# A change to a kernel

A Trainium2 kernel in Tile for eight cores. Each change is traced through the code before it is run; then its result is given, and at the end why.

## The inputs

From the reference program:

~~~python
D_MODEL = 1024
BATCH = 1
SEQ = 256
DEPTH = 2
HEAD_DIM = 64
EPS = 1e-6
WIN_Q_HEADS = 6
WIN_KV_HEADS = 2
WIN_GROUP = WIN_Q_HEADS // WIN_KV_HEADS
WINDOW = 128
WIN_BLOCK = WINDOW
DIFF_HEADS = 4
DIFF_QK_DIM = HEAD_DIM // 2
DIFF_V_DIM = HEAD_DIM
Q_BLOCK = 128
DN_HEADS = 6
DN_DK = HEAD_DIM
DN_DV = HEAD_DIM
DN_CHUNK = 64
CONV_W = 5
WIN_WIDTH = WIN_Q_HEADS * HEAD_DIM
DIFF_WIDTH = DIFF_HEADS * DIFF_V_DIM
DN_WIDTH = DN_HEADS * DN_DV
MIX_WIDTH = WIN_WIDTH + DIFF_WIDTH + DN_WIDTH
IN_SPLITS = (
    WIN_Q_HEADS * HEAD_DIM,
    WIN_KV_HEADS * HEAD_DIM,
    WIN_KV_HEADS * HEAD_DIM,
    DIFF_HEADS * 2 * DIFF_QK_DIM,
    DIFF_HEADS * 2 * DIFF_QK_DIM,
    DIFF_HEADS * DIFF_V_DIM,
    DN_HEADS * (2 * DN_DK + DN_DV),
    DN_HEADS * DN_DV,
    2 * DN_HEADS,
    2 * DN_HEADS,
)
MIX_IN = sum(IN_SPLITS)
D_FF = 2752
kernel_name = 'hybrid_parallel_head_encoder'
~~~

The reference program's inputs, by name, type and shape, before any split over the cores:

~~~text
x: bfloat16 [1, 256, 1024]
ln_ffn1: bfloat16 [2, 1024]
ffn1_w_in: bfloat16 [2, 1024, 5504]
ffn1_w_out: bfloat16 [2, 2752, 1024]
ln_mix: bfloat16 [2, 1024]
w_mix_in: bfloat16 [2, 1024, 2968]
conv_w: bfloat16 [2, 5, 1152]
sink_logits: bfloat16 [2, 6]
diff_lambda: bfloat16 [2, 4, 32]
diff_norm_g: bfloat16 [2, 64]
dn_A_log: bfloat16 [2, 2, 6]
dn_dt_bias: bfloat16 [2, 2, 6]
dn_norm_g: bfloat16 [2, 64]
w_mix_out: bfloat16 [2, 1024, 1024]
ln_ffn2: bfloat16 [2, 1024]
ffn2_w_in: bfloat16 [2, 1024, 5504]
ffn2_w_out: bfloat16 [2, 2752, 1024]
ln_final: bfloat16 [1024]
~~~

## The kernel

This version passes the check below. Parts that the changes do not touch are left out, as marked.

~~~python
import math
import numpy as np
import concourse.bass as bass
from concourse import mybir
ALU = mybir.AluOpType
AF = mybir.ActivationFunctionType
AX = mybir.AxisListType
BF = mybir.dt.bfloat16
F32 = mybir.dt.float32
F16 = mybir.dt.float16
G = [list(range(8))]
EIGHT = ("core_a", "core_b", "hbm")
NEG = -1.0e30
EPS = 1e-6
HC = (115, 115, 114)
WMC = 644
# ... lines 17 to 23 left out
def _tables():
    p = np.arange(128)
    ur = np.zeros((128, 2, 2, 3, 128), np.float32)
    mk = np.zeros((128, 2, 3, 128), np.float32)
    for d in range(2):
        w = d
        for t in range(2):
            for s, it in enumerate((w, 1 - w, 1 - w)):
                l = t * 128 + p[:, None]
                i = it * 128 + p[None, :]
                ur[:, d, t, s, :] = (l <= i) if d == 0 else (l >= i)
        for s in (0, 2):
            bad = (p[None, :] < p[:, None]) if d == 0 else (p[None, :] > p[:, None])
            mk[:, d, s, :] = np.where(bad, NEG, 0.0)
    lv = np.zeros((128, 2, 7, 128), np.float32)
    for l in range(7):
        bj, bi = p[:, None] >> l, p[None, :] >> l
        lv[:, 0, l, :] = (bi & 1 == 1) & (bj == bi - 1)
        lv[:, 1, l, :] = (bj & 1 == 1) & (bi == bj - 1)
# ... lines 43 to 45 left out
    wm = np.where(nd < -128, NEG, 0.0).astype(np.float32)
    per = np.zeros((8, 8), np.float32)
    for r in range(8):
        per[r, 0] = 2.0 ** (-8.0 * (r % 6 + 1) / 6)
        per[r, 1] = 2.0 ** (-8.0 * (r // 2 + 1) / 4)
        per[r, 2] = 1.0 if r % 2 == 0 else 0.0
        per[r, 3] = 1.0 if r % 2 == 1 else 0.0
    bo = np.zeros((128, 128), np.float32)
    bo[:64, :64] = 1
    bo[64:, 64:] = 1
    return ur, mk, lv, nd, wm, per, bo
def kernel(tc, ins, outs):
    nc = tc.nc
    V, S, PE, P, SY = nc.vector, nc.scalar, nc.tensor, nc.gpsimd, nc.sync
# ... lines 60 to 62 left out
    def table(name, arr):
        arr = arr.reshape(arr.shape[0], -1)
# ... lines 65 to 69 left out
    t_ur = table("t_ur", ur_np.astype(b16))
    t_mk = table("t_mk", mk_np.astype(b16))
    t_lv = table("t_lv", lv_np.astype(b16))
    t_nd = table("t_nd", nd_np.astype(b16))
    t_wm = table("t_wm", wm_np.astype(b16))
    t_per = table("t_per", per_np)
    t_bo = table("t_bo", bo_np.astype(b16))
    NOSYNC = mybir.DependencyInfo(mybir.DependencyClass.Sync, mybir.DependencyReason.DATA)
    with (
        tc.sbuf_pool(name="cst", bufs=1) as cst,
# ... lines 80 to 84 left out
    ):
        S.preload_act_table_set("natural_log_exp_and_others")
        pid = SY.snap(SY.partition_id())
        hd = SY.snap(pid % 6)
        dh = SY.snap(pid // 2)
        def bank():
            return psp.tile([128, 512], F32, name="bank")
        x = ins["x"]
        xt = [cst.tile([128, 1024], BF, name=f"xt{h}") for h in range(2)]
        for h in range(2):
# ... lines 95 to 104 stand in the diff
            w = ins[f"{name}_w_in"]
            for k in range(2):
                for c in range(0, 8, 4):
                    i = SY.dma_start(
                        out=t[:, c : c + 4, k * 344 : (k + 1) * 344],
                        in_=w[l, c * 128 : (c + 4) * 128, bass.ds(pid * 344 + k * 2752, 344)].rearrange(
                            "(c p) f -> p c f", p=128
                        ),
                    )
                    if dep is not None:
                        tc.add_manual_dep(i.ins, dep.ins.name, NOSYNC, reason="pace")
            wi[name, l] = t
        def load_wo(name, l, dep=None):
            t = wts.tile([115, 8, 3, 128], BF, name=f"wo_{name}")
            w = ins[f"{name}_w_out"][l].rearrange("(r h) f -> r h f", r=8)
            ii = []
            ii.append(SY.dma_start(out=t[0:114].rearrange("p r c f -> p r (c f)"),
                                   in_=w[:, 0:342, :].rearrange("r (p c) f -> p r (c f)", c=3)))
            ii.append(SY.dma_start(out=t[114:115, :, 0:2, :].rearrange("p r c f -> p r (c f)"),
                                   in_=w[:, 342:344, :].rearrange("r (p c) f -> p r (c f)", c=2)))
            if dep is not None:
                for i in ii:
                    tc.add_manual_dep(i.ins, dep.ins.name, NOSYNC, reason="pace")
            wo[name, l] = t
        wmraw = {}
        wm = {}
        wpk = {}
        def load_wm(l, dep=None):
            t = w1p.tile([128, 2968], BF, name="wmraw")
            i = SY.dma_start(out=t[:], in_=ins["w_mix_in"][l])
            if dep is not None:
                tc.add_manual_dep(i.ins, dep.ins.name, NOSYNC, reason="pace")
            wmraw[l] = t
        def pack_wm(l, engs):
            pk = w1p.tile([128, 8, WMC], BF, name="wpk")
            src = wmraw[l]
            n = [0]
            def cp(o, i):
                e = engs[n[0] % len(engs)]
                n[0] += 1
                (e.copy if e is S else e.tensor_copy)(o, i)
            def six(off, base, w=64):
                cp(pk[:, 0:6, off : off + w], src[:, base : base + 6 * w].rearrange("p (r c) -> p r c", c=w))
                cp(pk[:, 6:8, off : off + w], src[:, base : base + 2 * w].rearrange("p (r c) -> p r c", c=w))
            def kv(off, base):
                for a, b, s in ((0, 3, 0), (3, 6, 1), (6, 8, 0)):
                    cp(pk[:, a:b, off : off + 64],
                       src[:, base + 64 * s : base + 64 * s + 64].unsqueeze(1).broadcast_to([128, b - a, 64]))
            def pair(off, base):
                cp(pk[:, :, off : off + 64].rearrange("p (a b) c -> p a b c", b=2),
                   src[:, base : base + 256].rearrange("p (a c) -> p a c", c=64).unsqueeze(2).broadcast_to([128, 4, 2, 64]))
            six(0, 1408)
            six(64, 1792)
            six(128, 2176)
            six(192, 2560)
            six(256, 0)
            pair(320, 640)
            kv(384, 384)
            pair(448, 896)
            kv(512, 512)
            pair(576, 1152)
            for j, base in enumerate((2944, 2950, 2956, 2962)):
                for a, b, s in ((0, 6, 0), (6, 8, 0)):
                    V.tensor_scalar(out=pk[:, a:b, 640 + j], in0=src[:, base : base + b - a], scalar1=-1.0 if j < 2 else 1.0,
                                    scalar2=None, op0=ALU.mult)
            wpk[l] = pk
        wmo = {}
        def load_wmo(l, dep=None):
            a = wts.tile([128, 6, 128], BF, name=f"wmoa{l}")
            b = wts.tile([64, 4, 128], BF, name=f"wmob{l}")
            w = ins["w_mix_out"][l]
            ii = [
                SY.dma_start(out=a[0:64], in_=w[0:384].rearrange("(r p) f -> p r f", p=64)),
                SY.dma_start(out=a[64:128], in_=w[640:1024].rearrange("(r p) f -> p r f", p=64)),
                SY.dma_start(out=b[:], in_=w[384:640].rearrange("(r p) f -> p r f", p=64)),
            ]
            if dep is not None:
                for i in ii:
# ... lines 183 to 255 stand in the diff
            S.activation(sm[:, 8:10], sm[:, 8:10], AF.Exp)
            V.tensor_tensor(out=sm[:, 7:8], in0=sm[:, 9:10], in1=sm[:, 8:9], op=ALU.subtract)
            V.tensor_scalar(out=sm[:, 7:8], in0=sm[:, 7:8], scalar1=-lam_init, scalar2=None, op0=ALU.add)
            d["sm"] = sm
            prm[l] = d
# ... lines 261 to 271 stand in the diff
        V.memset(oneb[:], 1.0)
        epsc = cst.tile([128, 1], F32, name="epsc")
        V.memset(epsc[:], EPS)
        qkb = cst.tile([128, 1], F32, name="qkb")
        V.memset(qkb[0:64, :], math.log(0.125))
        V.memset(qkb[64:128, :], 0.0)
        wbias = cst.tile([128, 2, 256], F32, name="wbias")
        dbias = cst.tile([128, 256], F32, name="dbias")
        ra, rx, rs, ro, rd, rxt = {}, {}, {}, {}, {}, {}
        bufs = []
        for h in range(2):
            t = rcv.tile([115, 8, 3, 128], BF, name=f"ra{h}")
            bufs += [t[:]]
            for l in range(2):
                for n in ("ffn1", "ffn2"):
                    ra[n, l, h] = t
        for l in range(2):
            for ni, n in enumerate(("mix", "ffn2", "nxt")):
                for h in range(2):
                    if n == "nxt" and l == 1:
                        rx[n, l, h] = rcv.tile([128, 8, 130], BF, name=f"rx_{n}{l}{h}")
                        bufs += [rx[n, l, h][:]]
                        continue
                    par = (3 * l + ni) % 2
                    if (par, h) not in rxt:
                        rxt[par, h] = rcv.tile([128, 8, 128], BF, name=f"rx{par}{h}")
                        bufs += [rxt[par, h][:]]
                    rx[n, l, h] = rxt[par, h]
# ... lines 300 to 305 left out
            wm[l] = rcv.tile([128, 8, WMC], BF, name=f"wm{l}")
            bufs += [rd[l][:], wm[l][:]]
        nsem = 50
        with tc.collective(replica_groups=G, shared_outs=bufs, sems=nsem) as cc:
            sem_i = [0]
            def send(dst, src, repeat=None, rearrange=None):
                s = cc.sems[sem_i[0]]
                sem_i[0] += 1
                kw = dict(repeat=repeat) if repeat else dict(rearrange=rearrange)
# ... lines 315 to 320 stand in the diff
                    b = bank()
                    for c in range(4):
                        PE.matmul(b[:, c * 128 : (c + 1) * 128], lhsT=xt[h][:, (4 * q + c) * 128 : (4 * q + c + 1) * 128],
                                  rhs=idb[:], start=True, stop=True)
                    V.tensor_tensor(out=xg0[h][:, 4 * q : 4 * q + 4, :], in0=b[:].rearrange("p (c t) -> p c t", c=4),
                                    in1=g0[:, 4 * q : 4 * q + 4].unsqueeze(2).broadcast_to([128, 4, 128]), op=ALU.mult)
                junk = w1p.tile([128, 1024], BF, name="sw")
                ssc = cst.tile([128, 1], F32, name=f"ssc{h}")
                S.activation(junk[:], xt[h][:], AF.Square, accum_out=ssc[:])
                dg = cst.tile([128, 128], F32, name=f"dg{h}")
                V.tensor_scalar(out=dg[:], in0=idf[:], scalar1=ssc[:], scalar2=None, op0=ALU.mult)
                b = bank()
                PE.matmul(b[:, 0:128], lhsT=onef[:], rhs=dg[:], start=True, stop=True)
                r = wk.tile([128, 128], F32, name="rstd")
                S.activation(r[:], b[:, 0:128], AF.Ln, scale=1.0 / 1024, bias=epsc[:])
                S.activation(r[:], r[:], AF.Exp, scale=-0.5)
# ... lines 337 to 356 stand in the diff
                r = wk.tile([128, 128], F32, name="rstd")
                S.activation(r[:], b[:, 0:128], AF.Ln, scale=1.0 / 1024, bias=epsc[:])
                S.activation(r[:], r[:], AF.Exp, scale=-0.5)
                return r
            def silu(dst, src, shape, tag):
                p_, f_ = shape
                c = wk.tile([128, f_], F32, name=f"sc{tag}")
                e = wk.tile([128, f_], F32, name=f"se{tag}")
                V.tensor_scalar(out=c[0:p_, :], in0=src, scalar1=-80.0, scalar2=None, op0=ALU.max)
                S.activation(e[0:p_, :], c[0:p_, :], AF.Exp, scale=-1.0)
                S.activation(e[0:p_, :], e[0:p_, :], AF.Ln, bias=1.0)
                S.activation(e[0:p_, :], e[0:p_, :], AF.Exp, scale=-1.0)
# ... lines 369 to 375 stand in the diff
                sq = wk.tile([128, 128], BF, name="sq")
                S.activation(sq[:], xres[h][:], AF.Square)
                b2 = bank()
                PE.matmul(b2[0:1, 0:128], lhsT=oneb[:, 0:1], rhs=sq[:], start=True, stop=True)
                s1 = wk.tile([1, 128], F32, name="s1")
# ... lines 381 to 388 stand in the diff
                    act = wk.tile([115, 3, 128], BF, name="act")
                    for grp in ((0, 1), (2,)):
                        n = len(grp)
                        m = HC[grp[0]]
                        b = bank()
                        bv = b[:].rearrange("p (c g t) -> p c g t", c=2, g=2)
                        for ci, c in enumerate(grp):
# ... lines 396 to 402 left out
                        V.tensor_tensor(out=tv[0:m], in0=b[0:m, 0 : 256 * n].rearrange("p (c t) -> p c t", t=128),
                                        in1=rstds[h][0:m].unsqueeze(1).broadcast_to([m, 2 * n, 128]), op=ALU.mult)
                        e = wk.tile([115, n, 128], F32, name=f"ge{n}")
                        V.tensor_scalar(out=e[0:m], in0=tv[0:m, 0::2, :], scalar1=-80.0, scalar2=None, op0=ALU.max)
                        S.activation(e[0:m], e[0:m], AF.Exp, scale=-1.0)
                        S.activation(e[0:m], e[0:m], AF.Ln, bias=1.0)
                        S.activation(e[0:m], e[0:m], AF.Exp, scale=-1.0)
                        V.tensor_tensor(out=tv[0:m, 0::2, :], in0=tv[0:m, 0::2, :], in1=tv[0:m, 1::2, :], op=ALU.mult)
# ... lines 411 to 416 stand in the diff
                    seq = [(c, r) for c in range(3) for r in range(8)]
                    for j, (c, r) in enumerate(seq):
                        a, ww = ra[name, l, h][0 : HC[c], r, c, :], wt[0 : HC[c], r, c, :]
                        PE.matmul(b[:, 0:128], lhsT=a if last else ww, rhs=ww if last else a, start=(j == 0), stop=(j == 23))
                    if last:
                        xn = wk.tile([128, 128], F32, name="xn")
                        V.scalar_tensor_tensor(out=xn[:], in0=b[:, 0:128], scalar=0.5, in1=xresT[h][:], op0=ALU.mult, op1=ALU.add)
# ... lines 424 to 429 left out
                        V.tensor_tensor(out=fs[:, 0:128], in0=xn[:], in1=gfin[:], op=ALU.mult)
                        send(rx[key + (h,)][:], fs[:], repeat="R p t -> S p R t")
                    else:
                        publish(h, b[:, 0:128], 0.5, key, gk)
# ... lines 434 to 440 stand in the diff
                st = {}
                def proj(bank_, h, c):
                    i0 = None
                    for k in range(8):
                        i = PE.matmul(bank_[:, h * 128 : (h + 1) * 128], lhsT=w[:, k, c * 128 : (c + 1) * 128],
                                      rhs=rx[kin + (h,)][:, k, :], start=(k == 0), stop=(k == 7))
                        i0 = i0 or i
                    return i0
                def headnorm(src, n, tag):
                    sq = w1p.tile([64, n], BF, name=f"hsq{tag}")
                    S.activation(sq[:], src, AF.Square)
                    b = bank()
                    PE.matmul(b[0:64, 0:n], lhsT=oneb[0:64, :], rhs=sq[:], start=True, stop=True)
                    r = w1p.tile([64, n], F32, name=f"hr{tag}")
                    S.activation(r[:], b[0:64, 0:n], AF.Ln, scale=1.0 / 64, bias=epsc[0:64])
                    S.activation(r[:], r[:], AF.Exp, scale=-0.5)
# ... lines 457 to 461 left out
                bt = w1p.tile([128, 2, 2, 2], F32, name="bt")
                def halves(ap):
                    return ap.rearrange("p (a b) -> p a b", a=2)
                def main():
                    pq = bank()
                    bb = bank()
                    xq = w1p.tile([128, 260], BF, name="xq")
                    V.memset(xq[:, 0:2], 0.0)
                    V.memset(xq[:, 258:260], 0.0)
                    t4 = w1p.tile([128, 2, 4], F32, name="t4")
                    for h in range(2):
                        i = proj(pq, h, 0)
                        if h == 0:
                            st["first"] = i
                        for k in range(8):
                            PE.matmul(bb[:, h * 4 : h * 4 + 4], lhsT=rx[kin + (h,)][:, k, :], rhs=w[:, k, 640:644], start=(k == 0), stop=(k == 7))
                        b = bank()
                        PE.matmul(b[:, 0:128], lhsT=onef[0:8, :], rhs=rs[kin + (h,)][:], start=True, stop=True)
                        PE.matmul(b[:, 128:129], lhsT=rs[kin + (h,)][:], rhs=onef[0:8, 0:1], start=True, stop=True)
                        S.activation(rst[:, h, 0:129], b[:, 0:129], AF.Ln, scale=1.0 / 1024, bias=epsc[:])
                        S.activation(rst[:, h, 0:129], rst[:, h, 0:129], AF.Exp, scale=-0.5)
                        V.tensor_tensor(out=xq[:, 2 + h * 128 : 130 + h * 128], in0=pq[:, h * 128 : (h + 1) * 128], in1=rst[:, h, 0:128], op=ALU.mult)
                        V.scalar_tensor_tensor(out=t4[:, h, :], in0=bb[:, h * 4 : h * 4 + 4], scalar=rst[:, h, 128:129], in1=sm[:, 10:14],
# ... lines 485 to 491 stand in the diff
                    S.activation(n4[:], n4[:], AF.Ln, bias=1.0)
                    sp = w1p.tile([128, 2, 4], F32, name="sp")
                    V.scalar_tensor_tensor(out=sp[:], in0=t4[:], scalar=0.0, in1=n4[:], op0=ALU.max, op1=ALU.add)
                    gg = w1p.tile([128, 2, 2], F32, name="gg")
                    V.tensor_tensor(out=gg[:], in0=sp[:, :, 2:4], in1=sm[:, 1:3].unsqueeze(1).broadcast_to([128, 2, 2]), op=ALU.mult)
# ... lines 497 to 501 left out
                    silu(sqk[:], cq[:, 0:256], (128, 256), "a")
                    gcb = bank()
                    for d in range(2):
                        for jt in range(2):
# ... lines 506 to 508 left out
                            for j, (t, hl) in enumerate(ops):
                                PE.matmul(gcb[:, c0 : c0 + 1], lhsT=ur[:, d, t, s, :], rhs=ghl[:, hl, t, d : d + 1],
# ... lines 511 to 514 left out
                    for d in range(2):
                        b = bank()
                        PE.matmul(b[:, 0:384], lhsT=idb[:], rhs=mk[:, d].rearrange("p s i -> p (s i)"), start=True, stop=False)
                        for t, lo in ((d, 0), (1 - d, 128)):
                            for hl in range(2):
                                PE.matmul(b[:, lo:384], lhsT=ghl[:, hl, t, d : d + 1].broadcast_to([128, 128]),
                                          rhs=ur[:, d, t].rearrange("p s i -> p (s i)")[:, lo:384], start=False, stop=(t != d and hl == 1))
# ... lines 522 to 525 left out
                    b = bank()
                    PE.matmul(b[:, 0:256], lhsT=bo[:], rhs=s2[:], start=True, stop=True)
                    rn = w1p.tile([128, 256], F32, name="rn")
                    S.activation(rn[:], b[:, 0:256], AF.Ln, bias=epsc[:])
                    S.activation(rn[:], rn[:], AF.Exp, scale=-0.5, bias=qkb[:])
                    qt = w1p.tile([64, 256], F16, name="qt")
                    kt = w1p.tile([64, 256], F16, name="kt")
# ... lines 533 to 535 left out
                    for d in range(2):
                        dt_ = w1p.tile([128, 3, 128], F16, name=f"dec{d}")
                        df = dt_[:].rearrange("p s i -> p (s i)")
                        S.activation(df[:, 0:256], db[d][:, 0:256], AF.Exp, bias=ngc[:, 3 * d : 3 * d + 1])
                        S.activation(df[:, 256:384], db[d][:, 256:384], AF.Exp, bias=ngc[:, d + 1 : d + 2])
                        dec.append(dt_)
                    S.activation(bt[:, 0], sp[:, :, 0:2], AF.Exp, scale=-1.0)
                    V.tensor_scalar(out=bt[:, 1], in0=bt[:, 0], scalar1=-1.0, scalar2=None, op0=ALU.mult)
                    XB = [bank(), bank()]
                    YB = [bank(), bank()]
                    for d in range(2):
                        for t_ in (XB, YB):
                            PE.matmul(t_[d][:, 0:256], lhsT=idh[:], rhs=x0id[:, 0], start=True, stop=True)
                    kk = bank()
# ... lines 550 to 555 left out
                    for d in range(2):
                        t_ = w1p.tile([128, 3, 128], F16, name=f"nt{d}")
# ... lines 558 to 562 left out
                    X, Y = [x0id[:, 0], x0id[:, 0]], [x0id[:, 0], x0id[:, 0]]
                    for lev in range(7):
                        Z = []
                        zb = []
                        for d in range(2):
                            b = bank()
                            for m in range(2):
                                PE.matmul(b[:, m * 128 : (m + 1) * 128], lhsT=nt[d][:, 2 * m, :], rhs=X[d][:, m, :], start=True, stop=True)
                            zb.append(b)
                        for d in range(2):
# ... lines 573 to 579 stand in the diff
                        if lev < 6:
                            for d in range(2):
                                for m in range(2):
                                    PE.matmul(XB[d][:, m * 128 : (m + 1) * 128], lhsT=Y[d][:, m, :], rhs=Z[d][:, m, :], start=False, stop=True,
                                              skip_group_check=True)
                                xn = wk.tile([128, 2, 128], F16, name=f"X{d}")
                                S.copy(xn[:].rearrange("p m i -> p (m i)"), XB[d][:, 0:256])
                                nx.append(xn)
                        for d in range(2):
# ... lines 589 to 591 left out
                            yn = wk.tile([128, 2, 128], F16, name=f"Y{d}")
# ... lines 593 to 596 left out
                    qk = bank()
# ... lines 598 to 602 left out
                    for d in range(2):
                        t_ = w1p.tile([128, 3, 128], F16, name=f"pt{d}")
                        pt.append(t_)
                    vb = st["vb"]
                    uw, rv, un = [], [], []
                    for d in range(2):
                        b = bank()
# ... lines 610 to 613 left out
                    for d in range(2):
                        b = bank()
                        PE.matmul(b[:, 0:64], lhsT=nt[d][:, 1, :], rhs=uw[d][:], start=True, stop=True)
                        u = w1p.tile([128, 64], BF, name=f"rv{d}")
                        V.scalar_tensor_tensor(out=u[:], in0=b[:, 0:64], scalar=bt[:, 1, 1 - d, d : d + 1], in1=vb[:, d, 1, :],
                                               op0=ALU.mult, op1=ALU.add)
# ... lines 620 to 623 left out
                    ob = bank()
# ... lines 625 to 627 left out
                    for d in range(2):
                        b = bank()
# ... lines 630 to 639 left out
                    V.tensor_tensor(out=r[:], in0=r[:], in1=st["zg"][:], op=ALU.mult)
# ... lines 641 to 643 left out
                def fill():
# ... lines 645 to 661 left out
                    pa, pk_ = bank(), bank()
# ... lines 663 to 706 left out
                    V.scalar_tensor_tensor(out=pd[:], in0=pm[1][:], scalar=dsm[:, 5:6], in1=pm[0][:], op0=ALU.mult, op1=ALU.add)
                    b = bank()
# ... lines 709 to 711 left out
                    for q in range(2):
                        V.scalar_tensor_tensor(out=sw[:, q, :], in0=b[:, q * 256 : (q + 1) * 256], scalar=0.125, in1=wbias[:, q, :],
                                               op0=ALU.mult, op1=ALU.add)
                    yield
                    b = bank()
                    for t in range(2):
                        PE.matmul(b[:, t * 128 : (t + 1) * 128], lhsT=pd[:, t * 128 : (t + 1) * 128], rhs=idb[:], start=True, stop=True)
                    pdt = w1p.tile([128, 256], BF, name="pdt")
                    S.copy(pdt[:], b[:, 0:256])
                    b = bank()
# ... lines 722 to 725 left out
                    V.scalar_tensor_tensor(out=dsend[:], in0=b[0:64, 0:128], scalar=sm[0:64, 5:6], in1=r[:], op0=ALU.mult, op1=ALU.mult)
                    send(rd[l][:], dsend[:], repeat="R p t -> S p R t")
                    wsm = w1p.tile([128, 8], F32, name="wsm")
                    V.reduce_max(wsm[:, 0:2], sw[:], axis=AX.X)
                    V.tensor_scalar(out=wsm[:, 0:2], in0=wsm[:, 0:2], scalar1=sm[:, 0:1], scalar2=-1.0, op0=ALU.max, op1=ALU.mult)
                    yield
                    pw = w1p.tile([128, 2, 256], BF, name="pw")
                    for q in range(2):
                        S.activation(sw[:, q, :], sw[:, q, :], AF.Exp, bias=wsm[:, q : q + 1], accum_out=wsm[:, 2 + q : 3 + q])
                    S.activation(wsm[:, 4:6], wsm[:, 0:2], AF.Exp, bias=sm[:, 0:1])
                    V.tensor_tensor(out=wsm[:, 2:4], in0=wsm[:, 2:4], in1=wsm[:, 4:6], op=ALU.add)
                    V.reciprocal(wsm[:, 6:8], wsm[:, 2:4])
                    for q in range(2):
                        P.tensor_scalar(out=pw[:, q, :], in0=sw[:, q, :], scalar1=wsm[:, 6 + q : 7 + q], scalar2=None, op0=ALU.mult)
                    yield
                    b = bank()
                    for t in range(2):
                        for q in range(2):
                            PE.matmul(b[:, t * 256 + q * 128 : t * 256 + (q + 1) * 128], lhsT=pw[:, q, t * 128 : (t + 1) * 128], rhs=idb[:], start=True, stop=True)
                    pwt = w1p.tile([128, 2, 256], BF, name="pwt")
                    S.copy(pwt[:].rearrange("p t q -> p (t q)"), b[:])
                    b = bank()
# ... lines 748 to 750 left out
                    for h in range(2):
                        send(ro[l, h][0:64], owin[:, h, :], repeat="R p t -> S p R t")
                    zg = w1p.tile([64, 256], F32, name="zg")
                    silu(zg[:], zc[:], (64, 256), "a")
                    P.tensor_scalar(out=zg[:], in0=zg[:], scalar1=sm[0:64, 6:7], scalar2=None, op0=ALU.mult)
                    st["zg"] = zg
# ... lines 757 to 762 left out
                for h in range(2):
                    b = bank()
                    for d in range(4):
                        PE.matmul(b[:, 0:128], lhsT=wb[:, d, :], rhs=rd[l][:, 2 * d + h, :], start=(d == 0), stop=False)
                    for r_ in range(6):
                        PE.matmul(b[:, 0:128], lhsT=wa[:, r_, :], rhs=ro[l, h][:, r_, :], start=False, stop=(r_ == 5))
# ... lines 769 to 792 stand in the diff
                PE.matmul(b[:, h * 128 : (h + 1) * 128], lhsT=xres[h][:], rhs=idf[:], start=True, stop=True)
            for h in range(2):
                t_ = cst.tile([128, 128], F32, name=f"xresT{h}")
                V.tensor_copy(t_[:], b[:, h * 128 : (h + 1) * 128])
                xresT.append(t_)
            ffn("ffn2", 1, [rx["ffn2", 1, h] for h in range(2)], [rstd_row(("ffn2", 1, h)) for h in range(2)],
                ("nxt", 1), None, last=True)
            for h in range(2):
                fr = rx["nxt", 1, h]
                ss = wk.tile([128, 1], F32, name="fss")
                V.reduce_sum(ss[:], fr[:, :, 128:130], axis=AX.XY)
                S.activation(ss[:], ss[:], AF.Ln, scale=1.0 / 1024, bias=epsc[:])
                S.activation(ss[:], ss[:], AF.Exp, scale=-0.5)
                fo = wk.tile([128, 8, 128], BF, name="fo")
                V.tensor_scalar(out=fo[:], in0=fr[:, :, 0:128], scalar1=ss[:], scalar2=None, op0=ALU.mult)
                SY.dma_start(out=out[0, h * 128 : (h + 1) * 128, :], in_=fo[:].rearrange("p r d -> p (r d)"))
            assert sem_i[0] == nsem, sem_i[0]
~~~

## The check

Each version is built for the chip and then run in the instruction-level simulator with its race detector on. The run must end, and the outputs must be finite and agree with the reference within bounds. A version can fail by a data race, a semaphore race, a deadlock, NaN or inf, wrong values, a read of memory that it has not written, or a refusal by the build. The simulator fills memory that was never written with NaN and refuses most reads of bytes that still belong to an earlier tile. Tile gives a tile its slot at its first write; tiles of one tag take their slots in the order in which the code first writes them, while other ready work may be reordered; a deadlock over slots is found when the kernel is built.

## Change 1, to the kernel above

~~~diff
--- before.py
+++ after.py
@@ -95,10 +95,8 @@
             SY.dma_start(out=xt[h][:], in_=x[0, h * 128 : (h + 1) * 128, :])
         idf = cst.tile([128, 128], F32, name="idf")
         SY.dma_start(out=idf[:], in_=t_id[:, :])
-        xo = cst.tile([128, 2, 128], BF, name="xo")
-        SY.dma_start(out=xo[:], in_=x[0, :, bass.ds(pid * 128, 128)].rearrange("(h p) d -> p h d", p=128))
-        g0 = cst.tile([128, 8], BF, name="g0")
-        SY.dma_start(out=g0[:], in_=ins["ln_ffn1"][0, :].rearrange("(c p) -> p c", p=128))
+        gr = cst.tile([13, 128], BF, name="gr")
+        SY.dma_start(out=gr[0:8], in_=ins["ln_ffn1"][0, :].rearrange("(c p) -> c p", p=128))
         wi, wo = {}, {}
         def load_wi(name, l, dep=None):
             t = wts.tile([128, 8, 688], BF, name=f"wi_{name}")
@@ -183,73 +181,81 @@
                     tc.add_manual_dep(i.ins, dep.ins.name, NOSYNC, reason="pace")
             wmo[l] = (a, b)
         load_wi("ffn1", 0)
+        xo = cst.tile([128, 2, 128], BF, name="xo")
+        SY.dma_start(out=xo[:], in_=x[0, :, bass.ds(pid * 128, 128)].rearrange("(h p) d -> p h d", p=128))
+        SY.dma_start(out=gr[8:9], in_=ins["ln_ffn1"][1:2, bass.ds(pid * 128, 128)])
+        SY.dma_start(out=gr[9:11], in_=ins["ln_mix"][:, bass.ds(pid * 128, 128)])
+        SY.dma_start(out=gr[11:13], in_=ins["ln_ffn2"][:, bass.ds(pid * 128, 128)])
         load_wm(0)
         load_wo("ffn1", 0)
-        def cload(name, tab, shape, dt=BF, bc=None):
+        def cload(name, tab, shape, dt=BF, dep=None):
             t = cst.tile(shape, dt, name=name)
             flat = t[:] if len(shape) == 2 else t[:].rearrange(
                 {3: "p a b -> p (a b)", 4: "p a b c -> p (a b c)", 5: "p a b c d -> p (a b c d)"}[len(shape)])
-            SY.dma_start(out=flat, in_=tab[:, :])
+            i = SY.dma_start(out=flat, in_=tab[:, :])
+            if dep is not None:
+                tc.add_manual_dep(i.ins, dep.ins.name, NOSYNC, reason="pace")
             return t
-        per = cst.tile([128, 8], F32, name="per")
-        SY.dma_start(out=per[:], in_=t_per[bass.ds(pid, 1), :].broadcast_to([128, 8]))
-        mk = cload("mk", t_mk, [128, 2, 3, 128])
-        ur = cload("ur", t_ur, [128, 2, 2, 3, 128])
-        lv = cload("lv", t_lv, [128, 2, 7, 128])
-        ndt = cload("ndt", t_nd, [128, 2, 256])
-        wmt = cload("wmt", t_wm, [128, 2, 256])
-        bo = cload("bo", t_bo, [128, 128])
+        def paced(dep, **kw):
+            i = SY.dma_start(**kw)
+            if dep is not None:
+                tc.add_manual_dep(i.ins, dep.ins.name, NOSYNC, reason="pace")
+        def load_rows():
+            per = cst.tile([128, 8], F32, name="per")
+            SY.dma_start(out=per[:], in_=t_per[bass.ds(pid, 1), :].broadcast_to([128, 8]))
+            cr = cst.tile([10, 192], BF, name="cr")
+            SY.dma_start(out=cr[:].rearrange("a (s c) -> a s c", s=3),
+                         in_=ins["conv_w"][:].rearrange("l t (s c) -> (l t) s c", s=3)[:, :, bass.ds(hd * 64, 64)])
+            nr = cst.tile([4, 64], BF, name="nr")
+            SY.dma_start(out=nr[0:2], in_=ins["diff_norm_g"][:, :])
+            SY.dma_start(out=nr[2:4], in_=ins["dn_norm_g"][:, :])
+            sr = cst.tile([1, 266], BF, name="sr")
+            SY.dma_start(out=sr[:, 0:4], in_=ins["dn_A_log"][:, :, bass.ds(hd, 1)].rearrange("l j o -> o (l j)"))
+            SY.dma_start(out=sr[:, 4:8], in_=ins["dn_dt_bias"][:, :, bass.ds(hd, 1)].rearrange("l j o -> o (l j)"))
+            SY.dma_start(out=sr[:, 8:10], in_=ins["sink_logits"][:, bass.ds(hd, 1)].rearrange("l o -> o l"))
+            SY.dma_start(out=sr[:, 10:266], in_=ins["diff_lambda"][:].rearrange("l a b -> (l a b)").unsqueeze(0))
+            mk = cload("mk", t_mk, [128, 2, 3, 128])
+            ur = cload("ur", t_ur, [128, 2, 2, 3, 128])
+            bo = cload("bo", t_bo, [128, 128])
+            return per, cr, nr, sr, mk, ur, bo
+        per, cr, nr, sr, mk, ur, bo = load_rows()
         gcol = {}
-        def load_g(key, src, l):
-            t = cst.tile([128, 1], BF, name=f"g_{key}{l}")
-            SY.dma_start(out=t[:], in_=src[l, bass.ds(pid * 128, 128)].rearrange("(p o) -> p o", o=1))
-            f = cst.tile([128, 2], F32, name=f"gf_{key}{l}")
-            P.tensor_copy(f[:, 0:1], t[:])
-            P.tensor_scalar(out=f[:, 1:2], in0=t[:], scalar1=0.5, scalar2=None, op0=ALU.mult)
-            gcol[key, l] = f
-        load_g("mix", ins["ln_mix"], 0)
-        load_g("ffn2", ins["ln_ffn2"], 0)
-        load_g("ffn1", ins["ln_ffn1"], 1)
-        load_g("mix", ins["ln_mix"], 1)
-        load_g("ffn2", ins["ln_ffn2"], 1)
+        gall = cst.tile([128, 13], F32, name="gall")
+        ghalf = cst.tile([128, 13], F32, name="ghalf")
         gfin = cst.tile([128, 128], BF, name="gfin")
-        SY.dma_start(out=gfin[:], in_=ins["ln_final"][bass.ds(pid * 128, 128)].unsqueeze(0).broadcast_to([128, 128]))
         prm = {}
+        shared = {}
         def load_prm(l):
+            if not shared:
+                b = bank()
+                PE.matmul(b[:, 0:10], lhsT=cr[:, 0:128], rhs=idb[0:10, 0:10], start=True, stop=True)
+                PE.matmul(b[0:64, 16:26], lhsT=cr[:, 128:192], rhs=idb[0:10, 0:10], start=True, stop=True)
+                PE.matmul(b[0:64, 32:36], lhsT=nr[:], rhs=idb[0:4, 0:4], start=True, stop=True)
+                PE.matmul(b[:, 64:330], lhsT=oneb[0:1, 0:1].broadcast_to([1, 128]), rhs=sr[:], start=True, stop=True)
+                pall = cst.tile([128, 330], F32, name="pall")
+                V.tensor_copy(pall[:, 0:10], b[:, 0:10])
+                V.tensor_copy(pall[0:64, 16:36], b[0:64, 16:36])
+                V.tensor_copy(pall[:, 64:330], b[:, 64:330])
+                shared["p"] = pall
+            pall = shared["p"]
             d = {}
-            cw = cst.tile([128, 2, 5], BF, name=f"cw{l}")
-            w = ins["conv_w"]
-            for b, (pa, o) in enumerate(((0, 0), (64, 384))):
-                SY.dma_start(out=cw[pa : pa + 64, 0, :], in_=w[l, :, bass.ds(hd * 64 + o, 64)].rearrange("t c -> c t"))
-            SY.dma_start(out=cw[0:64, 1, :], in_=w[l, :, bass.ds(hd * 64 + 768, 64)].rearrange("t c -> c t"))
-            cwf = cst.tile([128, 2, 5], F32, name=f"cwf{l}")
-            P.tensor_copy(cwf[:, 0, :], cw[:, 0, :])
-            P.tensor_copy(cwf[0:64, 1, :], cw[0:64, 1, :])
             dq = cst.tile([128, 5, 128], BF, name=f"dgq{l}")
             dv = cst.tile([64, 5, 64], BF, name=f"dgv{l}")
             for t in range(5):
-                P.tensor_scalar(out=dq[:, t, :], in0=idb[:], scalar1=cwf[:, 0, t : t + 1], scalar2=None, op0=ALU.mult)
-                P.tensor_scalar(out=dv[:, t, :], in0=idb[0:64, 0:64], scalar1=cwf[0:64, 1, t : t + 1], scalar2=None, op0=ALU.mult)
+                V.tensor_scalar(out=dq[:, t, :], in0=idb[:], scalar1=pall[:, 5 * l + t : 5 * l + t + 1], scalar2=None, op0=ALU.mult)
+            for t in range(5):
+                V.tensor_scalar(out=dv[:, t, :], in0=idb[0:64, 0:64], scalar1=pall[0:64, 16 + 5 * l + t : 17 + 5 * l + t], scalar2=None, op0=ALU.mult)
             d["dq"], d["dv"] = dq, dv
-            raw = cst.tile([128, 8], BF, name=f"raw{l}")
-            SY.dma_start(out=raw[:, 0:1], in_=ins["sink_logits"][l : l + 1, bass.ds(hd, 1)].broadcast_to([128, 1]))
-            for j in range(2):
-                SY.dma_start(out=raw[:, 1 + j : 2 + j], in_=ins["dn_A_log"][l, j : j + 1, bass.ds(hd, 1)].broadcast_to([128, 1]))
-                SY.dma_start(out=raw[:, 3 + j : 4 + j], in_=ins["dn_dt_bias"][l, j : j + 1, bass.ds(hd, 1)].broadcast_to([128, 1]))
-            SY.dma_start(out=raw[0:64, 5:6], in_=ins["diff_norm_g"][l, :].rearrange("(p o) -> p o", o=1))
-            SY.dma_start(out=raw[0:64, 6:7], in_=ins["dn_norm_g"][l, :].rearrange("(p o) -> p o", o=1))
             sm = cst.tile([128, 14], F32, name=f"sm{l}")
-            P.tensor_copy(sm[:, 0:1], raw[:, 0:1])
-            P.memset(sm[:, 10:12], 0.0)
-            P.tensor_copy(sm[:, 12:14], raw[:, 3:5])
+            V.tensor_copy(sm[:, 0:1], pall[:, 72 + l : 73 + l])
+            V.memset(sm[:, 10:12], 0.0)
+            V.tensor_copy(sm[:, 12:14], pall[:, 68 + 2 * l : 70 + 2 * l])
             lam_init = 0.8 - 0.6 * math.exp(-0.3 * l)
-            P.tensor_scalar(out=sm[0:64, 5:6], in0=raw[0:64, 5:6], scalar1=1.0 - lam_init, scalar2=None, op0=ALU.mult)
-            P.tensor_copy(sm[0:64, 6:7], raw[0:64, 6:7])
-            S.activation(sm[:, 1:3], raw[:, 1:3], AF.Exp)
+            V.tensor_scalar(out=sm[0:64, 5:6], in0=pall[0:64, 32 + l : 33 + l], scalar1=1.0 - lam_init, scalar2=None, op0=ALU.mult)
+            V.tensor_copy(sm[0:64, 6:7], pall[0:64, 34 + l : 35 + l])
+            S.activation(sm[:, 1:3], pall[:, 64 + 2 * l : 66 + 2 * l], AF.Exp)
             V.tensor_scalar(out=sm[:, 1:3], in0=sm[:, 1:3], scalar1=-1.0, scalar2=None, op0=ALU.mult)
-            dl = cst.tile([128, 4, 32], BF, name=f"dl{l}")
-            SY.dma_start(out=dl[:].rearrange("p a b -> p (a b)"),
-                         in_=ins["diff_lambda"][l].rearrange("a b -> (a b)").unsqueeze(0).broadcast_to([128, 128]))
+            dl = pall[:, 74 + 128 * l : 202 + 128 * l].rearrange("p (a b) -> p a b", a=4)
             pr = cst.tile([128, 2, 32], F32, name=f"pr{l}")
             V.tensor_tensor(out=pr[:], in0=dl[:, 0::2, :], in1=dl[:, 1::2, :], op=ALU.mult)
             V.reduce_sum(sm[:, 8:10], pr[:], axis=AX.X)
@@ -261,11 +267,11 @@
         idb = cst.tile([128, 128], BF, name="idb")
         V.tensor_copy(idb[:], idf[:])
         idh = cst.tile([128, 128], F16, name="idh")
-        P.tensor_copy(idh[:], idf[:])
-        x0id = cst.tile([128, 2, 2, 128], F16, name="x0id")
-        for a in range(2):
+        x0id = cst.tile([128, 1, 2, 128], F16, name="x0id")
+        def late_consts():
+            V.tensor_copy(idh[:], idf[:])
             for b in range(2):
-                P.tensor_copy(x0id[:, a, b, :], idf[:])
+                V.tensor_copy(x0id[:, 0, b, :], idf[:])
         onef = cst.tile([128, 128], F32, name="onef")
         V.memset(onef[:], 1.0)
         oneb = cst.tile([128, 64], BF, name="oneb")
@@ -315,6 +321,10 @@
                 inc = cc.remote_dma_broadcast_einops(dst, src, remote_sem=s, **kw)
                 cc.wait_inc(s, inc, acquire=[dst])
             xg0 = [rxt[1, h] for h in range(2)]
+            b = bank()
+            PE.matmul(b[:, 0:8], lhsT=gr[0:8, :], rhs=idb[0:8, 0:8], start=True, stop=True)
+            g0 = cst.tile([128, 8], F32, name="g0")
+            V.tensor_copy(g0[:], b[:, 0:8])
             rstd0 = []
             for h in range(2):
                 for q in range(2):
@@ -337,20 +347,24 @@
                 rstd0.append(r)
             xres = [cst.tile([128, 128], F32, name=f"xres{h}") for h in range(2)]
             gx = [cst.tile([128, 128], F32, name=f"gx{h}") for h in range(2)]
-            b = bank()
-            for h in range(2):
-                PE.matmul(b[:, h * 128 : (h + 1) * 128], lhsT=xo[:, h, :], rhs=idb[:], start=True, stop=True)
-            for h in range(2):
-                V.tensor_copy(xres[h][:], b[:, h * 128 : (h + 1) * 128])
-                P.tensor_tensor(out=gx[h][:], in0=xres[h][:], in1=gcol["mix", 0][:, 0:1].broadcast_to([128, 128]), op=ALU.mult)
-            V.scalar_tensor_tensor(out=wbias[:], in0=ndt[:], scalar=per[:, 0:1], in1=wmt[:], op0=ALU.mult, op1=ALU.add)
-            V.tensor_scalar(out=dbias[:], in0=ndt[:, 0, :], scalar1=per[:, 2:3], scalar2=None, op0=ALU.mult)
-            V.scalar_tensor_tensor(out=dbias[:], in0=ndt[:, 1, :], scalar=per[:, 3:4], in1=dbias[:], op0=ALU.mult, op1=ALU.add)
-            V.tensor_scalar(out=dbias[:], in0=dbias[:], scalar1=per[:, 1:2], scalar2=None, op0=ALU.mult)
-            pack_wm(0, [P, V])
-            send(wm[0][:], wpk[0][:], rearrange="R p S f -> S p R f")
-            load_wmo(0)
-            load_prm(0)
+            def own_slices():
+                b = bank()
+                PE.matmul(b[:, 0:13], lhsT=gr[:], rhs=idb[0:13, 0:13], start=True, stop=True)
+                V.tensor_copy(gall[:], b[:, 0:13])
+                V.tensor_scalar(out=ghalf[:], in0=gall[:], scalar1=0.5, scalar2=None, op0=ALU.mult)
+                for key, j in ((("ffn1", 1), 8), (("mix", 0), 9), (("mix", 1), 10), (("ffn2", 0), 11), (("ffn2", 1), 12)):
+                    gcol[key] = (gall[:, j : j + 1], ghalf[:, j : j + 1])
+                b = bank()
+                for h in range(2):
+                    PE.matmul(b[:, h * 128 : (h + 1) * 128], lhsT=xo[:, h, :], rhs=idb[:], start=True, stop=True)
+                for h in range(2):
+                    V.tensor_copy(xres[h][:], b[:, h * 128 : (h + 1) * 128])
+                    scale_gx(h, ("mix", 0))
+            def att_bias(ndt, wmt):
+                V.scalar_tensor_tensor(out=wbias[:], in0=ndt[:], scalar=per[:, 0:1], in1=wmt[:], op0=ALU.mult, op1=ALU.add)
+                V.tensor_scalar(out=dbias[:], in0=ndt[:, 0, :], scalar1=per[:, 2:3], scalar2=None, op0=ALU.mult)
+                V.scalar_tensor_tensor(out=dbias[:], in0=ndt[:, 1, :], scalar=per[:, 3:4], in1=dbias[:], op0=ALU.mult, op1=ALU.add)
+                V.tensor_scalar(out=dbias[:], in0=dbias[:], scalar1=per[:, 1:2], scalar2=None, op0=ALU.mult)
             def rstd_row(key):
                 b = bank()
                 PE.matmul(b[:, 0:128], lhsT=onef[0:8, :], rhs=rs[key][:], start=True, stop=True)
@@ -369,7 +383,7 @@
                 V.tensor_tensor(out=dst, in0=c[0:p_, :], in1=e[0:p_, :], op=ALU.mult)
             def publish(h, b_ap, factor, key, gk):
                 xg = wk.tile([128, 128], BF, name="xg")
-                V.scalar_tensor_tensor(out=xg[:], in0=b_ap, scalar=gcol[gk][:, (1 if factor == 0.5 else 0) : (2 if factor == 0.5 else 1)],
+                V.scalar_tensor_tensor(out=xg[:], in0=b_ap, scalar=gcol[gk][1 if factor == 0.5 else 0],
                                        in1=gx[h][:], op0=ALU.mult, op1=ALU.add)
                 send(rx[key + (h,)][:], xg[:], repeat="R p t -> S p R t")
                 V.scalar_tensor_tensor(out=xres[h][:], in0=b_ap, scalar=float(factor), in1=xres[h][:], op0=ALU.mult, op1=ALU.add)
@@ -381,8 +395,8 @@
                 S.copy(s1[:], b2[0:1, 0:128])
                 send(rs[key + (h,)][:], s1[:], repeat="R p t -> S (R p) t")
             def scale_gx(h, gk):
-                P.tensor_tensor(out=gx[h][:], in0=xres[h][:], in1=gcol[gk][:, 0:1].broadcast_to([128, 128]), op=ALU.mult)
-            def ffn(name, l, rhs, rstds, key, gk, last=False, gnext=None):
+                S.activation(gx[h][:], xres[h][:], AF.Copy, scale=gcol[gk][0])
+            def ffn(name, l, rhs, rstds, key, gk, last=False, gnext=None, mid=None):
                 w = wi[name, l]
                 first = None
                 for h in range(2):
@@ -411,6 +425,8 @@
                         V.tensor_tensor(out=act[0:m, grp[0] : grp[0] + n, :], in0=tv[0:m, 0::2, :], in1=e[0:m], op=ALU.mult)
                         send(ra[name, l, h][0:m, :, grp[0] : grp[0] + n, :], act[0:m, grp[0] : grp[0] + n, :],
                              repeat="R p c t -> S p R c t")
+                if mid is not None:
+                    mid()
                 wt = wo[name, l]
                 for h in range(2):
                     b = bank()
@@ -434,7 +450,7 @@
                         if gnext is not None:
                             scale_gx(h, gnext)
                 return first
-            def mixer(l, key, gk, gnext):
+            def mixer(l, key, gk, gnext, on_conv):
                 sm, dgq, dgv = prm[l]["sm"], prm[l]["dq"], prm[l]["dv"]
                 w = wm[l]
                 kin = ("mix", l)
@@ -485,7 +501,8 @@
                                                op0=ALU.mult, op1=ALU.add)
                     cq = bank()
                     for t in range(5):
-                        PE.matmul(cq[:, 0:256], lhsT=dgq[:, t, :], rhs=xq[:, t : t + 256], start=(t == 0), stop=(t == 4))
+                        st["conv"] = PE.matmul(cq[:, 0:256], lhsT=dgq[:, t, :], rhs=xq[:, t : t + 256], start=(t == 0), stop=(t == 4))
+                    on_conv(st["conv"])
                     n4 = w1p.tile([128, 2, 4], F32, name="n4")
                     V.scalar_tensor_tensor(out=n4[:], in0=t4[:], scalar=-1.0, in1=t4[:], op0=ALU.mult, op1=ALU.max)
                     S.activation(n4[:], n4[:], AF.Exp, scale=-1.0)
@@ -573,7 +590,7 @@
                             z = wk.tile([128, 2, 128], F16, name=f"z{d}")
                             for m in range(2):
                                 V.scalar_tensor_tensor(out=z[:, m, :], in0=zb[d][:, m * 128 : (m + 1) * 128],
-                                                       scalar=bt[:, 1, (d if m == 0 else 1 - d), d : d + 1], in1=lv[:, 1 - d, lev, :],
+                                                       scalar=bt[:, 1, (d if m == 0 else 1 - d), d : d + 1], in1=late["lv"][:, 1 - d, lev, :],
                                                        op0=ALU.mult, op1=ALU.mult)
                             Z.append(z)
                             nx, ny = [], []
@@ -769,24 +786,40 @@
                     publish(h, b[:, 0:128], 1.0, key, gk)
                     scale_gx(h, gnext) if gnext is not None else None
                 return st["first"]
-            f1 = ffn("ffn1", 0, xg0, rstd0, ("mix", 0), ("mix", 0), gnext=("ffn2", 0))
-            m1 = mixer(0, ("ffn2", 0), ("ffn2", 0), ("ffn1", 1))
-            load_wi("ffn2", 0, f1)
-            load_wo("ffn2", 0, f1)
-            load_wm(1, f1)
-            load_wi("ffn1", 1, m1)
-            load_wo("ffn1", 1, m1)
-            load_wmo(1, m1)
-            load_prm(1)
-            pack_wm(1, [P])
+            def mid0():
+                own_slices()
+                pack_wm(0, [V])
+                send(wm[0][:], wpk[0][:], rearrange="R p S f -> S p R f")
+                late_consts()
+                load_prm(0)
+            late = {}
+            def conv0(dep):
+                late["lv"] = cload("lv", t_lv, [128, 2, 7, 128], dep=dep)
+                ndt = cload("ndt", t_nd, [128, 2, 256], dep=dep)
+                wmt = cload("wmt", t_wm, [128, 2, 256], dep=dep)
+                att_bias(ndt, wmt)
+                load_wmo(0, dep)
+                load_wi("ffn2", 0, dep)
+                load_wo("ffn2", 0, dep)
+                load_wm(1, dep)
+                load_wi("ffn1", 1, dep)
+                load_wo("ffn1", 1, dep)
+                load_wmo(1, dep)
+                paced(dep, out=gfin[:], in_=ins["ln_final"][bass.ds(pid * 128, 128)].unsqueeze(0).broadcast_to([128, 128]))
+            def conv1(dep):
+                load_wi("ffn2", 1, dep)
+                load_wo("ffn2", 1, dep)
+            ffn("ffn1", 0, xg0, rstd0, ("mix", 0), ("mix", 0), gnext=("ffn2", 0), mid=mid0)
+            mixer(0, ("ffn2", 0), ("ffn2", 0), ("ffn1", 1), conv0)
+            def mid1():
+                pack_wm(1, [V])
+                load_prm(1)
+            ffn("ffn2", 0, [rx["ffn2", 0, h] for h in range(2)], [rstd_row(("ffn2", 0, h)) for h in range(2)],
+                ("nxt", 0), ("ffn1", 1), gnext=("mix", 1), mid=mid1)
             send(wm[1][:], wpk[1][:], rearrange="R p S f -> S p R f")
-            f2 = ffn("ffn2", 0, [rx["ffn2", 0, h] for h in range(2)], [rstd_row(("ffn2", 0, h)) for h in range(2)],
-                     ("nxt", 0), ("ffn1", 1), gnext=("mix", 1))
-            load_wi("ffn2", 1, f2)
-            load_wo("ffn2", 1, f2)
             ffn("ffn1", 1, [rx["nxt", 0, h] for h in range(2)], [rstd_row(("nxt", 0, h)) for h in range(2)],
                 ("mix", 1), ("mix", 1), gnext=("ffn2", 1))
-            mixer(1, ("ffn2", 1), ("ffn2", 1), None)
+            mixer(1, ("ffn2", 1), ("ffn2", 1), None, conv1)
             xresT = []
             b = bank()
             for h in range(2):
~~~

### Trace

1. Hunks in the diff's order:
- Head: `xo` moves later and the [128,8] `g0` load becomes `gr` [13,128], rows 0:8 by DMA.
- Loads: `gr` rows 8:13, `cload`/`paced` with `dep`, and `load_rows` giving `per, cr, nr, sr, mk, ur, bo`.
- Parameters: `load_g` goes, replaced by `gall` and `ghalf`. `load_prm` transposes rows through one `bank()` into `pall` [128,330].
- Constants: `x0id` shrinks to [128,1,2,128], and its fill moves to `late_consts`.
- Start: `g0` comes from a PE transpose.
- `own_slices` and `att_bias` become functions.
- `publish` indexes a tuple, and `scale_gx` moves to ScalarE.
- `ffn` gains `mid`, `mixer` gains `on_conv`, and `lv` is read as `late["lv"]`.
- Tail: `mid0`, `conv0`, `conv1` and `mid1` reorder loads, packing and sends.

2. `gr` rows 0:8. The DMA `gr[0:8]` takes "(c p) -> c p", giving [8,128]. `PE.matmul(b[:, 0:8], lhsT=gr[0:8, :], rhs=idb[0:8, 0:8]` has K=8, M=128, N=8, so b[p,c] = ln[c*128+p]. The old `g0` held the same values. `V.tensor_copy(g0[:], b[:, 0:8])` reads just the 8 written columns. `idb` is written by `V.tensor_copy(idb[:], idf[:])` earlier in the code. This is sound.

3. `own_slices`. Rows 8 (1 row), 9:11 and 11:13 fill `gr` to 13 rows. The matmul has K=13, N=13, and the copy is `b[:, 0:13]`, all written. Column map: 8 is ffn1 layer 1, 9 and 10 are mix 0 and 1, 11 and 12 are ffn2 0 and 1. The tuple of keys agrees with that. Are all gcol keys present before use? `publish(..., ("mix",0))` runs after `mid()` in `ffn`, and `mid0` calls `own_slices` first. Later keys are set in the same call. `scale_gx` is defined before `ffn` runs. Closed.

4. `scale_gx`: `S.activation(gx[h][:], xres[h][:], AF.Copy, scale=gcol[gk][0])`. The scale is a [128,1] fp32 SBUF column. The Trainium skill's ScalarE page lists per-partition pointer scales as legal and says copy appears in every table set. The value is xres times gain, as before.

5. `load_rows`. `cr` holds 10 rows (l,t) by 3 slices of 64: q at 0:64, k at 64:128, v at 128:192. `sr` is filled at 0:4, 4:8, 8:10 and 10:266, so all 266 columns are written. `nr` rows 0:2 and 2:4 are both written. No gap in the SBUF rows.

6. `load_prm`, first call, bank written by four matmuls:
- `b[:, 0:10]`: columns 0 to 9, all partitions.
- `b[0:64, 16:26]`: columns 16 to 25, partitions 0 to 63.
- `b[0:64, 32:36]`: columns 32 to 35, partitions 0 to 63.
- `b[:, 64:330]`: 266 columns.
Operands: K=10, K=10, K=4 and K=1; `oneb[0:1, 0:1].broadcast_to([1, 128])` gives M=128. 330 fp32 columns fit within 512. Does a later start=True hurt an earlier product? The Trainium skill's PSUM page says `first_mm` clears bits, not data, and no group accumulates further, so the earlier data stay.

7. The reads back, same call:
- `V.tensor_copy(pall[:, 0:10], b[:, 0:10])` is covered.
- `V.tensor_copy(pall[:, 64:330], b[:, 64:330])` is covered.
- `V.tensor_copy(pall[0:64, 16:36], b[0:64, 16:36])` reads columns 16 to 35. Written are 16 to 25 and 32 to 35.
Who writes columns 26 to 31? No matmul in this tile names them: the second ends at 26 and the third begins at 32. That is 6 columns on 64 partitions.

8. Could those columns hold something this tile owns? `bank()` hands out [128,512] tiles that share the slots of one tag. Before `mid0`, several banks went to the x transposes (all 512 columns), to the sum matmuls and to the ffn. A reused slot therefore carries an earlier tile's bytes in columns 26 to 31, and an unused one carries the NaN fill. PSUM's `first_mm` clears bits over the bank but writes no data to unaddressed columns, so no zero is put there. The later consumers read `pall[0:64, 16 + 5*l + t]` (16 to 25) and 32 to 35, so the six columns do no harm to values. But the check refuses the read itself, whatever uses the result. This access fails on any schedule.

9. `load_prm` consumers: `pall[:, 72+l]` is sr column 8+l, the sink; 68+2l is dt_bias; 64+2l is A_log; 74+128l is lambda. All offsets agree with `sr`. `dl[:, 0::2, :]` and `dl[:, 1::2, :]` start on partition 0, so there is no quadrant trouble.

10. Loads gated on the conv matmul. `conv0` is called after `st["conv"]`, so `lv` exists before level 0 uses `late["lv"]`. Could `load_wm(1)` block on its slot? `wmraw[0]` was read by `pack_wm(0)` in `mid0`, before the mixer. The `wi_ffn1` and `wo_ffn1` reuses follow ffn1 layer 0, already traced. `conv1` reuses the ffn2 weights after ffn2 layer 0 is done. No cycle shows in the printed lines.

11. `att_bias` now runs inside `conv0`. `fill` reads `wbias` after several yields, and the interleaving of `main` and `fill` stands in left-out lines, as does the `dbias` read. This cannot be settled from the print.

12. Sends. wm 0 now goes within `mid0`, after ffn1's activation sends, and wm 1 after ffn2 layer 0. `sem_i` counts the same number of sends, in the same code order on all cores, so `nsem = 50` still agrees. The first mixer reads `wm[0]` after its send, and the second after `wm[1]`'s.

13. `x0id[:, 0]` is the only printed read of the shrunken tile. `late_consts` writes both inner slots and `idh` in `mid0`, before the mixer's use.

14. Weighing: the three copies into `pall` leave out the gaps 10:16 and 36:64 but span 26:32. That read of unwritten PSUM columns is certain and comes in the first ffn's `mid0`, ahead of the unsettled `att_bias` order. The forecast is a refused read of bytes that the bank's current tile never wrote.

Verdict before the run: it reads memory that it has not written, or goes out of bounds (chance of passing: 7 in 100).

### Result

The version read memory that it had not written, or went out of bounds.

~~~text
concourse.bass_interp.WorkerFailure: Worker process crashed during simulation: 1 (exit code 1), 2 (exit code 1), 3 (exit code 1), 4 (exit code 1), 5 (exit code 1), 6 (exit code 1), 7 (exit code 1), 8 (exit code 1)
Worker 1 raised RuntimeError: Attempt to read data for psum tensor bank_445 (id: 14) accessed memory that's potentially conflicting with
- bank_246 (line 91, id: 7)
(The other workers' errors are in this exception's `raised`, and on stderr.)
~~~

## Trying a fix

Steps 7 and 8 found this fault. The message's `bank_445` is the bank of the first `load_prm` call, and `bank_246` is the earlier tile whose bytes remain in columns 26 to 31, read by `V.tensor_copy(pall[0:64, 16:36], b[0:64, 16:36])`. The repair must copy only written columns.

~~~diff
--- before.py
+++ after.py
@@ -235,5 +235,6 @@
                 pall = cst.tile([128, 330], F32, name="pall")
                 V.tensor_copy(pall[:, 0:10], b[:, 0:10])
-                V.tensor_copy(pall[0:64, 16:36], b[0:64, 16:36])
+                V.tensor_copy(pall[0:64, 16:26], b[0:64, 16:26])
+                V.tensor_copy(pall[0:64, 32:36], b[0:64, 32:36])
                 V.tensor_copy(pall[:, 64:330], b[:, 64:330])
                 shared["p"] = pall
~~~

The two copies read columns 16 to 25 and 32 to 35, exactly what the matmuls write, and every printed consumer of `pall` stays inside the copied columns. No slot, semaphore or byte is added. What remains is what the first stop hid: the order of `att_bias` against `fill`, which rests on left-out lines. That risk is moderate. Chance of passing: 77 in 100.

The patched version passed the check.

The pass confirms that the copy over the gap was the refused read, and nothing printed refuses the rest of change 1; the patched version was not run on a chip. The patch cures the fault: no unwritten column is read, and every value used stays the same. It gives up one wide copy for two narrower ones. A `V.memset` of `b[0:64, 26:32]` before the wide copy would be another place, at the cost of writing columns that nothing uses; it was not run.

## Why change 1 failed

The rule is the check's, and it holds for most reads: a read, in SBUF or PSUM, may take in only bytes that were written as part of the tile being read, whether or not a consumer uses them. Before the change `load_prm` kept it: the parameters came by DMA into the SBUF tiles `cw`, `raw` and `dl`, and each read there named only partitions and columns that a DMA had filled.

On a chip the stale columns would only be copied into `pall[0:64, 26:32]`, which no printed line reads: 16 to 25 and 32 to 35 are used. The skill's PSUM page says `first_mm` clears bits, not data, so stale values stay readable and harmless here. Only the checker objects; a chip run was not run.

The trace in hindsight. The forecast was right, and steps 7 and 8 decided it. Step 8 left open whether the slot held an earlier tile's bytes or the NaN fill; the message settles it as an earlier tile.

Step 11 rested on left-out lines for the order of `att_bias` against the reads of `wbias` and `dbias`. Its words that `fill` reads `wbias` after several yields are not borne out by the print: every printed `yield` of `fill` comes after that read. The patched version keeps that order unchanged and passes, so the doubt closes for the simulator. Steps 10 and 12 found no cycle and an unchanged send count, and the patched version bears them out.

To carry over. When several small products are packed into one PSUM tile and copied out with fewer wide copies, compare each copy's column range with the union of the ranges written on those partitions; a gap between two products is a refused read even if nothing uses it.
